# A change to a kernel

A Trainium2 kernel in Tile for eight cores. Each change is traced through the code before it is run; then its result is given, and at the end why.

## The inputs

From the reference program:

~~~python
D_MODEL = 1024
BATCH = 1
SEQ = 256
DEPTH = 2
HEAD_DIM = 64
EPS = 1e-6
A_HEADS = 4
A_PATTERNS = ((128, 1), (512, 4), (2048, 16))
A_BLOCK = 128
ROPE_THETA = 500000.0
ROPE_DIM = HEAD_DIM // 4
R_HEADS = 4
R_QK_DIM = 64
R_V_DIM = 128
R_CHUNK = 128
R_ROPE_THETA = 10000.0
S_CHANNELS = 256
S_GROUP = 16
S_GROUPS = S_CHANNELS // S_GROUP
S_STATE = 64
A_WIDTH = A_HEADS * HEAD_DIM
R_WIDTH = R_HEADS * R_V_DIM
MIX_WIDTH = A_WIDTH + R_WIDTH + S_CHANNELS
IN_SPLITS = (A_WIDTH, A_WIDTH, A_WIDTH, R_HEADS * R_QK_DIM, R_HEADS * R_QK_DIM, R_WIDTH, R_WIDTH, S_CHANNELS)
IN_COLS = sum(IN_SPLITS)
D_FF = 2816
N_EXPERTS = 8
TOP_K = 2
D_FF_EXPERT = 3584
kernel_name = "hybrid_dilated_retention_s5_moe_block"
_drawn_inputs = setup_float32
def setup_float32(seed: int = 0) -> dict:
    key = jax.random.key(0)
    ks = iter(jax.random.split(key, 32))
    f32 = jnp.float32
    L = DEPTH
    NE = (DEPTH + 1) // 2
    NO = DEPTH // 2
    G, P = S_GROUPS, S_STATE
    def nrm(shape, scale):
        return jax.random.normal(next(ks), shape, f32) * scale
    return {
        "x": nrm((BATCH, SEQ, D_MODEL), 1.0),
        "norm1_g": 1.0 + nrm((L, D_MODEL), 0.02),
        "w_in": nrm((L, D_MODEL, IN_COLS), D_MODEL ** -0.5),
        "q_norm_g": 1.0 + nrm((L, HEAD_DIM), 0.02),
        "k_norm_g": 1.0 + nrm((L, HEAD_DIM), 0.02),
        "ret_gn_g": 1.0 + nrm((L, R_WIDTH), 0.02),
        "ssm_a_re": -0.5 + nrm((L, G, P), 0.01),
        "ssm_a_im": jnp.pi * jnp.arange(P, dtype=f32)[None, None, :] + nrm((L, G, P), 0.01),
        "ssm_b_re": nrm((L, G, P, S_GROUP), (2 * S_GROUP) ** -0.5),
        "ssm_b_im": nrm((L, G, P, S_GROUP), (2 * S_GROUP) ** -0.5),
        "ssm_c_re": nrm((L, G, S_GROUP, P), 0.5),
        "ssm_c_im": nrm((L, G, S_GROUP, P), 0.5),
        "ssm_d": nrm((L, S_CHANNELS), 0.5),
        "ssm_log_dt": jax.random.uniform(next(ks), (L, G), f32, math.log(1e-3), math.log(1e-1)),
        "ssm_glu_w": nrm((L, S_CHANNELS, S_CHANNELS), S_CHANNELS ** -0.5),
        "ssm_glu_b": nrm((L, S_CHANNELS), 0.01),
        "w_out": nrm((L, MIX_WIDTH, D_MODEL), MIX_WIDTH ** -0.5),
        "norm2_g": 1.0 + nrm((L, D_MODEL), 0.02),
        "ffn_w_gate": nrm((NE, D_MODEL, D_FF), D_MODEL ** -0.5),
        "ffn_w_up": nrm((NE, D_MODEL, D_FF), D_MODEL ** -0.5),
        "ffn_w_down": nrm((NE, D_FF, D_MODEL), D_FF ** -0.5),
        "moe_router": nrm((NO, D_MODEL, N_EXPERTS), D_MODEL ** -0.5),
        "moe_w_gate": nrm((NO, N_EXPERTS, D_MODEL, D_FF_EXPERT), D_MODEL ** -0.5),
        "moe_w_up": nrm((NO, N_EXPERTS, D_MODEL, D_FF_EXPERT), D_MODEL ** -0.5),
        "moe_w_down": nrm((NO, N_EXPERTS, D_FF_EXPERT, D_MODEL), D_FF_EXPERT ** -0.5),
    }
def setup_float32(seed=0):
    import zlib
    import numpy as np
    out = dict(_drawn_inputs(seed))
    spreads = {}
    factors = {'q_norm_g': 8.0, 'k_norm_g': 8.0, 'ssm_a_re': 39.228, 'ssm_glu_b': 22.123}
    for name, (base, spread) in spreads.items():
        noise = np.random.default_rng([zlib.crc32(name.encode()), seed]).standard_normal(out[name].shape)
        drawn = base * np.exp(spread * noise) if base else spread * noise
        out[name] = jnp.asarray(drawn.astype(out[name].dtype))
    for name, factor in factors.items():
        out[name] = (out[name] * factor).astype(out[name].dtype)
    return out
def setup_inputs():
    return {k: jnp.asarray(v).astype(jnp.bfloat16) for k, v in setup_float32(0).items()}
~~~

## The kernel

This version passes the check below. Parts that the changes do not touch are left out, as marked.

~~~python
import ml_dtypes
import numpy as np
import concourse.bass as bass
from concourse import mybir
BF = mybir.dt.bfloat16
HF = mybir.dt.float16
F32 = mybir.dt.float32
AF = mybir.ActivationFunctionType
OP = mybir.AluOpType
AXX = mybir.AxisListType.X
CORES = ("core_a", "core_b", "hbm")
GROUPS = [list(range(8))]
EPS = 1e-6
NEG = -1e30
W_EARLY = 480 + 256 + 256
W_LATE = 64 + 2
SLOT = 8192
def input_shard_spec():
    return {
        "ssm_a_re": (None, CORES, None),
        "ssm_a_im": (None, CORES, None),
        "ssm_b_re": (None, CORES, None, None),
# ... lines 23 to 35 left out
def rope_table(theta, rot):
    half = rot // 2
    inv = np.power(np.float32(theta), -np.arange(half, dtype=np.float32) * np.float32(2.0) / np.float32(rot))
    ang = np.arange(256, dtype=np.float32)[:, None] * inv[None, :].astype(np.float32)
    c, s = np.cos(ang.astype(np.float64)), np.sin(ang.astype(np.float64))
    return np.concatenate([c, c], 1), np.concatenate([-s, s], 1)
# ... lines 42 to 50 left out
    early = np.zeros((8, 128, W_EARLY), np.float32)
    late = np.zeros((128, W_LATE), np.float32)
# ... lines 53 to 71 left out
def kernel(tc, ins, outs):
    nc = tc.nc
    V, S, G, T = nc.vector, nc.scalar, nc.gpsimd, nc.tensor
    pid = nc.partition_id()
# ... lines 76 to 80 left out
    d_late = nc.inline_tensor(l_np, name="tab_late")
    d_rank = nc.inline_tensor(u_np, name="tab_rank")
    d_time = nc.inline_tensor(t_np, name="tab_time")
    d_eye = nc.inline_tensor(np.eye(128, dtype=np.float32), name="tab_eye")
    SYNC = mybir.DependencyInfo(mybir.DependencyClass.Sync, mybir.DependencyReason.DATA)
    big_cm = tc.sbuf_pool(name="big", bufs=1)
    persist_cm = tc.sbuf_pool(name="persist", bufs=1)
    psum_mm_cm = tc.tile_pool(name="psmm", bufs=4, space=bass.MemoryType.PSUM)
    psum_tp_cm = tc.tile_pool(name="pstp", bufs=2, space=bass.MemoryType.PSUM)
    psum_ac_cm = tc.tile_pool(name="psac", bufs=2, space=bass.MemoryType.PSUM)
    big = big_cm.__enter__()
    persist = persist_cm.__enter__()
    psmm = psum_mm_cm.__enter__()
    pstp = psum_tp_cm.__enter__()
    psac = psum_ac_cm.__enter__()
    def mm_tile(name):
        return psmm.tile([128, 512], F32, name=name, tag="mm")
    def ac_tile(name):
        return psac.tile([128, 512], F32, name=name, tag="ac")
    def at(shape, dt, name, off):
        return big.tile(shape, dt, name=name, tag=name, offset=off)
    h_mine = persist.tile([128, 256], F32, name="h_mine")
    identb = persist.tile([128, 128], BF, name="identb")
    identh = persist.tile([128, 128], HF, name="identh")
    identf = persist.tile([128, 128], F32, name="identf")
    onesf = persist.tile([128, 128], F32, name="onesf")
    gT = persist.tile([128, 40], F32, name="gT")
    gmine = persist.tile([128, 4], F32, name="gmine")
    wr = persist.tile([128, 8], BF, name="wr")
    wrg = persist.tile([128, 8], F32, name="wrg")
    late = persist.tile([128, W_LATE], F32, name="late")
    iot = persist.tile([128, 256], BF, name="iot")
    uxb = persist.tile([128, 2, 256], BF, name="uxb")
    early_cm = tc.sbuf_pool(name="early", bufs=1)
    early = early_cm.__enter__()
    wk_cm = tc.sbuf_pool(name="work", bufs=1)
    wk = wk_cm.__enter__()
    def wt(shape, dt, name, bufs=1):
        return wk.tile(shape, dt, name=name, tag=name, bufs=bufs)
    WIN = 14 * SLOT
    FFO = WIN + 9728
    SECT = [("U", 0, [(2304, 32, pid)]), ("K", 512, [(256, 64, head), (1024, 64, head)]),
# ... lines 123 to 125 left out
    def bulk(dst, src_, throttle=True):
        i = nc.sync.dma_start(out=dst, in_=src_)
        if throttle:
            if len(chain) >= 3:
                tc.add_manual_dep(i.ins, chain[-3].ins.name, SYNC, reason="bulk loads leave the queue to exchanges")
            chain.append(i)
    def load_win(l, before_gate=None):
        wv = ins["w_in"][l].rearrange("(k p) c -> p k c", p=128)
        w = {}
        for nm, off, parts in SECT:
            if nm == "G" and before_gate is not None:
                before_gate()
            wid = sum(p[1] for p in parts)
            w[nm] = at([128, 8, wid], BF, f"win{l}{nm}", WIN + off)
            d = 0
            for base, n, idx in parts:
                bulk(w[nm][:, :, d:d + n], wv[:, :, bass.ds(idx * n + base, n)], l == 1)
                d += n
        return w
    zt = wk.tile([128, 512], BF, name="zt", tag="zh")
    V.memset(zt[:], 0.0)
    one1 = early.tile([128, 1], F32, name="one1")
    V.memset(one1[:], 0.0)
    x_sb = at([128, 2, 1024], BF, "x_sb", 12 * SLOT)
    nc.sync.dma_start(out=x_sb[:], in_=ins["x"][0].rearrange("(t p) d -> p t d", p=128))
    nc.scalar.dma_start(out=identf[:], in_=d_eye[:, :])
    dum0 = early.tile([128, 1], F32, name="dum0")
    with tc.manual_schedule(engines={mybir.EngineType.Activation}):
        S.activation(dum0[:], one1[:], AF.Exp)
    rows = early.tile([20, 128], BF, name="rows")
    rows2 = early.tile([20, 128], BF, name="rows2")
    nc.sync.dma_start(out=rows[0:16, :], in_=ins["norm1_g"][:, :].rearrange("l (k p) -> (l k) p", p=128))
    nc.sync.dma_start(out=rows[16:18, :], in_=ins["ssm_a_re"][:, :, :].rearrange("l g p -> l (g p)"))
    nc.sync.dma_start(out=rows[18:20, :], in_=ins["ssm_a_im"][:, :, :].rearrange("l g p -> l (g p)"))
    ldt = early.tile([128, 2], BF, name="ldt")
    with nc.allow_non_contiguous_dma(reason="per-state parameters"):
        for g in range(2):
            nc.scalar.dma_start(out=ldt[64 * g:64 * g + 64, :],
                                in_=ins["ssm_log_dt"][:, g].partition_broadcast(64))
    ttab = at([128, 256], F32, "ttab", 11 * SLOT)
    nc.scalar.dma_start(out=ttab[:], in_=d_time[:, :])
    tab = early.tile([128, W_EARLY], F32, name="tab")
    def load_tab():
        nc.sync.dma_start(out=tab[:], in_=d_early[bass.ds(pid * 128, 128), :])
    win = [load_win(0, load_tab), None]
    bri = early.tile([128, 2, 2, 16], BF, name="bri")
    nc.sync.dma_start(out=bri[:, :, 0, :], in_=ins["ssm_b_re"][:, :, :, :].rearrange("l g p c -> (g p) l c"))
    nc.sync.dma_start(out=bri[:, :, 1, :], in_=ins["ssm_b_im"][:, :, :, :].rearrange("l g p c -> (g p) l c"))
    cbd = early.tile([32, 2, 2, 128], BF, name="cbd")
    V.memset(cbd[:], 0.0)
    for g in range(2):
        for ri, nm in enumerate(("ssm_c_re", "ssm_c_im")):
            nc.sync.dma_start(out=cbd[16 * g:16 * g + 16, :, ri, 64 * g:64 * g + 64],
                              in_=ins[nm][:, g].rearrange("l c p -> c l p"))
    gq = early.tile([128, 2, 2, 64], BF, name="gq")
    nc.sync.dma_start(out=gq[:, :, 0, :], in_=ins["q_norm_g"][:, :].partition_broadcast(128))
    nc.sync.dma_start(out=gq[:, :, 1, :], in_=ins["k_norm_g"][:, :].partition_broadcast(128))
    nc.sync.dma_start(out=rows2[0:16, :], in_=ins["norm2_g"][:, :].rearrange("l (k p) -> (l k) p", p=128))
    nc.sync.dma_start(out=rows2[16:20, :], in_=ins["ssm_glu_b"][:, :].rearrange("l (k p) -> (l k) p", p=128))
    gng = early.tile([128, 2, 128], BF, name="gng")
    nc.sync.dma_start(out=gng[:], in_=ins["ret_gn_g"][:, bass.ds(head * 128, 128)].partition_broadcast(128))
    dsk = early.tile([128, 2, 32], BF, name="dsk")
    nc.sync.dma_start(out=dsk[:], in_=ins["ssm_d"][:, :].partition_broadcast(128))
    gluw = early.tile([128, 2, 2, 256], BF, name="gluw")
    wo = early.tile([128, 2, 8, 128], BF, name="wo")
    def load_out(l):
        bulk(gluw[:, l], ins["ssm_glu_w"][l].rearrange("(k p) c -> p k c", p=128))
        bulk(wo[:, l], ins["w_out"][l].rearrange("(k p) c -> p k c", p=128))
    load_out(0)
    fg = at([128, 8, 352], BF, "fg", FFO)
    fu = at([128, 8, 352], BF, "fu", FFO + 5632)
    fd = at([128, 3, 1024], BF, "fd", FFO + 11264)
    fact = at([128, 3, 256], HF, "fact", FFO + 17408)
    for kh in range(2):
        ks = slice(4 * kh, 4 * kh + 4)
        bulk(fg[:, ks], ins["ffn_w_gate"][0].rearrange("(k p) c -> p k c", p=128)[:, ks])
        bulk(fu[:, ks], ins["ffn_w_up"][0].rearrange("(k p) c -> p k c", p=128)[:, ks])
    bulk(fd[:, 0:2, :], ins["ffn_w_down"][0, 0:256].rearrange("(k p) c -> p k c", p=128))
    bulk(fd[0:96, 2, :], ins["ffn_w_down"][0, 256:352])
    gv = ins["moe_w_gate"][0, 0].rearrange("(k p) f -> p k f", p=128)
    uv = ins["moe_w_up"][0, 0].rearrange("(k p) f -> p k f", p=128)
    dv = ins["moe_w_down"][0, 0].rearrange("(k p) d -> p k d", p=128)
    def load_gu(nm, view, q, slot):
        t = at([128, 8, 512], BF, f"{nm}{q}", slot * SLOT)
        for kh in range(4):
            bulk(t[:, 2 * kh:2 * kh + 2, :], view[:, 2 * kh:2 * kh + 2, 512 * q:512 * q + 512])
        return t
    def load_d(q, slot):
        t = at([128, 4, 1024], BF, f"d{q}", slot * SLOT)
        for kh in range(4):
            bulk(t[:, kh, :], dv[:, 4 * q + kh, :])
        return t
    V.memset(onesf[:], 1.0)
    mhalf = persist.tile([128, 4], F32, name="mhalf")
    V.memset(mhalf[:], -0.5)
    bbd = early.tile([128, 2, 2, 32], HF, name="bbd")
    V.memset(bbd[:], 0.0)
    BT = early.tile([32, 2, 2, 128], HF, name="BT")
    CT = early.tile([128, 2, 3, 32], HF, name="CT")
    def warm(src_, count):
        n = min(512, src_.shape[-1])
        dps = psac.tile([128, 512], F32, name="warm", tag="ac")
        for _ in range(count):
            T.matmul(dps[:, 0:n], lhsT=src_[:, 0:128], rhs=src_[:, 0:n], start=True, stop=True)
    def rsqrt(dst, src_, eps):
        n = src_.shape[1]
        t = wt([128, n], F32, f"rs_t{n}", 2)
        V.tensor_scalar(out=t[:], in0=src_, scalar1=eps, scalar2=None, op0=OP.add)
        G.tensor_tensor(out=dst, in0=t[:], in1=mhalf[:, 0:n], op=OP.pow)
    def prep_b(l):
        p1 = wt([128, 2, 16], F32, "bbp", 2)
        V.tensor_scalar(out=p1[:, 0, :], in0=bri[:, l, 1, :], scalar1=fim[:, l:l + 1], scalar2=None, op0=OP.mult)
        V.tensor_scalar(out=p1[:, 1, :], in0=bri[:, l, 0, :], scalar1=fim[:, l:l + 1], scalar2=None, op0=OP.mult)
        for g in range(2):
            r = slice(64 * g, 64 * g + 64)
            c = slice(16 * g, 16 * g + 16)
            V.scalar_tensor_tensor(out=bbd[r, l, 0, c], in0=bri[r, l, 0, :], scalar=fre[r, l:l + 1], in1=p1[r, 0, :],
                                   op0=OP.mult, op1=OP.subtract)
            V.scalar_tensor_tensor(out=bbd[r, l, 1, c], in0=bri[r, l, 1, :], scalar=fre[r, l:l + 1], in1=p1[r, 1, :],
                                   op0=OP.mult, op1=OP.add)
        pb = pstp.tile([32, 2, 128], HF, name="pb", tag="tp")
        pc = pstp.tile([128, 2, 32], BF, name="pc", tag="tp")
        for ri in range(2):
            T.transpose(pc[:, ri, :], cbd[:, l, ri, :], identb[0:32, 0:32])
        for ri in range(2):
            T.transpose(pb[:, ri, :], bbd[:, l, ri, :], identh[:])
        return pb, pc
    def prep_c(l, pb, pc):
        V.tensor_copy(BT[:, l], pb[:])
        V.tensor_copy(CT[:, l, 0, :], pc[:, 0, :])
        V.tensor_scalar(out=CT[:, l, 1:3, :], in0=pc[:], scalar1=-1.0, scalar2=None, op0=OP.mult)
    TWO_PI = 6.2831845
    MAGIC = 12582912.0
    sp = {}
    def st(name, shape=(128, 2)):
        sp[name] = early.tile(list(shape), F32, name="s_" + name)
        return sp[name]
    def vtt(o, a, b_, op):
        V.tensor_tensor(out=o, in0=a, in1=b_, op=op)
    def gtt(o, a, b_, op):
        G.tensor_tensor(out=o, in0=a, in1=b_, op=op)
    scn = [0]
    def scr(shape, name, off):
        scn[0] += 1
        return at(shape, F32, f"{name}{scn[0]}", 11 * SLOT + off)
    def frac(dst, src_):
        n = src_.shape[1]
        t = wt([128, n], F32, "frac_t") if n < 16 else scr([128, n], "frac_w", 1024)
        V.tensor_scalar(out=t[:], in0=src_, scalar1=MAGIC, scalar2=MAGIC, op0=OP.add, op1=OP.subtract)
        vtt(dst, src_, t[:], OP.subtract)
    cosT = early.tile([128, 2, 256], F32, name="cosT")
    sinT = early.tile([128, 2, 256], F32, name="sinT")
    def trig(l):
        ang = scr([128, 256], "ang", 2048 + 3072 * l)
        fr = scr([128, 256], "angf", 3072 + 3072 * l)
        V.tensor_scalar(out=ang[:], in0=ttab[:], scalar1=phi[:, l:l + 1], scalar2=None, op0=OP.mult)
        frac(fr[:], ang[:])
        S.activation(sinT[:, l, :], fr[:], AF.Sin, scale=TWO_PI)
        fr2 = scr([128, 256], "angg", 4096 + 3072 * l)
        V.tensor_scalar(out=ang[:], in0=ang[:], scalar1=0.25, scalar2=None, op0=OP.add)
        frac(fr2[:], ang[:])
        S.activation(cosT[:, l, :], fr2[:], AF.Sin, scale=TWO_PI)
# ... lines 288 to 295 left out
    def xtr(k2):
        pst = psmm.tile([128, 2, 256], BF, name="xtp", tag="mm")
        for kk in range(2):
            for b in range(2):
                k = 2 * k2 + kk
                T.transpose(pst[:, kk, 128 * b:128 * b + 128], x_sb[:, b, 128 * k:128 * k + 128], identb[:])
        xps.append(pst)
    xtr(0)
    pt = pstp.tile([128, 20], BF, name="pt", tag="tp")
# ... lines 305 to 318 left out
    def hi(k):
        S.activation(xhi[k][:], xps[k // 2][:, k % 2, :], AF.Copy, scale=gT[:, k:k + 1])
    def rem(k):
        V.scalar_tensor_tensor(out=xlo[k][:], in0=xps[k // 2][:, k % 2, :], scalar=gT[:, k:k + 1], in1=xhi[k][:],
                               op0=OP.mult, op1=OP.subtract)
# ... lines 324 to 334 left out
    V.tensor_scalar(out=th[:], in0=th[:], scalar1=1.0 / (2.0 * np.pi), scalar2=None, op0=OP.mult)
# ... lines 336 to 346 left out
    ssq0 = early.tile([128, 2], F32, name="ssq0")
    junk = at([128, 1024], BF, "junk", 12 * SLOT + 4096)
    for b in range(2):
        S.activation(junk[:], x_sb[:, b, :], AF.Square, scale=1.0 / 32.0, accum_out=ssq0[:, b:b + 1])
    warm(zt, 4)
    r0 = early.tile([128, 2], F32, name="r0")
    trig(0)
    rsqrt(r0[:], ssq0[:], EPS)
    S.activation(dum0[:], one1[:], AF.Tanh)
    prw = st("prw", (128, 4))
    def prep_f(l):
        c, s_, m_ = cosT[:, l, 1:2], sinT[:, l, 1:2], mag[:, l:l + 1]
        q = slice(l, l + 1)
        V.tensor_scalar(out=prw[:, 0:1], in0=c, scalar1=m_, scalar2=-1.0, op0=OP.mult, op1=OP.add)
        vtt(prw[:, 1:2], s_, m_, OP.mult)
        vtt(prw[:, 2:3], prw[:, 1:2], aii[:, q], OP.mult)
        vtt(prw[:, 3:4], prw[:, 0:1], aii[:, q], OP.mult)
        V.scalar_tensor_tensor(out=fre[:, q], in0=prw[:, 0:1], scalar=ari[:, q], in1=prw[:, 2:3], op0=OP.mult, op1=OP.add)
        V.scalar_tensor_tensor(out=fim[:, q], in0=prw[:, 1:2], scalar=ari[:, q], in1=prw[:, 3:4], op0=OP.mult, op1=OP.subtract)
    gtab = early.tile([128, 2, 3, 64], F32, name="gtab")
    gngh = early.tile([128, 2, 128], F32, name="gngh")
    dskf = early.tile([128, 2, 32], F32, name="dskf")
    glubh = early.tile([128, 4], F32, name="glubh")
    def prep_g(l):
        G.tensor_scalar(out=gtab[:, l, 0, :], in0=gq[:, l, 0, :], scalar1=0.125, scalar2=None, op0=OP.mult)
        for sg in (1, 2):
            G.tensor_copy(gtab[:, l, sg, :], gq[:, l, 1, :])
    def prep_m(l):
        G.tensor_scalar(out=gngh[:, l], in0=gng[:, l], scalar1=0.5, scalar2=None, op0=OP.mult)
        G.tensor_copy(dskf[:, l], dsk[:, l])
    def gather(dst, src_, pattern="R p f -> S p R f", **kw):
        with tc.collective(replica_groups=GROUPS, shared_outs=[dst], sems=1) as cc:
            (recv,) = cc.sems
            cc.remote_dma_broadcast_einops(dst, src_, remote_sem=recv, **({"rearrange": pattern} if kw.get("a2a") else {"repeat": pattern}))
            cc.wait_inc(recv, 16, acquire=[dst])
    last_pay = [None]
    def send_h(gcol, name, pool=None, router=None):
        pl = wk if pool is None else pool
        nx = 2 if router is None else 18
        wid = 256 + 2 * nx
        pay = wt([128, 292], HF, "hpay")
        sq = wt([128, 256], F32, "hsq")
        S.activation(sq[:], h_mine[:], AF.Square, scale=1.0 / 32.0)
        V.tensor_scalar(out=pay[:, 0:256], in0=h_mine[:], scalar1=gmine[:, gcol:gcol + 1], scalar2=None, op0=OP.mult)
        ps = psac.tile([128, nx], F32, name="ssqp", tag="ac")
        for b in range(2):
            if router is not None:
                T.matmul(ps[:, 2 + 8 * b:10 + 8 * b], lhsT=h_mine[:, 128 * b:128 * b + 128], rhs=router[:], start=True, stop=True)
        for b in range(2):
            T.matmul(ps[:, b:b + 1], lhsT=sq[:, 128 * b:128 * b + 128], rhs=onesf[:, 0:1], start=True, stop=True)
        sums = pay[:, 256:wid].bitcast(BF)
        V.tensor_copy(sums[:, 0:nx], ps[:])
        last_pay[0] = V.tensor_tensor(out=sums[:, nx:2 * nx], in0=ps[:], in1=sums[:, 0:nx], op=OP.subtract)
        recv = at([128, 8, wid], HF, name, 18 * SLOT) if pool is None else pool.tile([128, 8, wid], HF, name=name)
        gather(recv[:], pay[:, 0:wid])
        warm(pay[:, 0:256], 18)
        ssq = pl.tile([128, nx], F32, name=f"ssq{nx}", tag=f"ssq{nx}")
        V.tensor_reduce(out=ssq[:], in_=recv[:, :, 256:wid].bitcast(BF).rearrange("p s (h b) -> p b s h", h=2), axis=mybir.AxisListType.XY, op=OP.add)
        r = pl.tile([128, 2], F32, name="rstd", tag="rstd")
        rsqrt(r[:], ssq[:, 0:2], EPS)
        if router is not None:
            return recv, r, ssq
        return recv, r
    def mixers(l, xs, rstd, lo):
        w = win[l]
        if l == 0:
            region = region0
        else:
            region = tc.manual_schedule(engines={mybir.EngineType.PE, mybir.EngineType.DVE, mybir.EngineType.Activation})
            region.__enter__()
        rq3 = wt([128, 3], F32, "rq3")
        V.tensor_copy(rq3[:, 0:1], rstd[:, bass.ds(half, 1)])
        V.tensor_copy(rq3[:, 1:3], rstd[:])
        r8 = wt([128, 3], F32, "r8")
        V.tensor_scalar(out=r8[:], in0=rq3[:], scalar1=0.125, scalar2=None, op0=OP.mult)
        def proj(dst, sect, tok, last=True, first=True):
            for k in range(8):
                T.matmul(dst, lhsT=(xs[k][:, tok] if isinstance(xs, list) else xs[:, k, tok]), rhs=w[sect][:, k, :],
                         start=(first and k == 0), stop=(last and k == 7))
        blk = [slice(0, 128), slice(128, 256)]
        mine = bass.ds(half * 128, 128)
        PU = mm_tile("PU")
        for b in range(2):
            proj(PU[:, 32 * b:32 * b + 32], "U", blk[b])
        US = wt([128, 2, 32], HF, "US")
        for b in range(2):
            V.tensor_scalar(out=US[:, b, :], in0=PU[:, 32 * b:32 * b + 32], scalar1=rstd[:, b:b + 1], scalar2=None, op0=OP.mult)
        PK = mm_tile("PK")
        def proj_lo(dst, sect, tok, last=False):
            for k in range(8):
                T.matmul(dst, lhsT=lo[k][:, tok], rhs=w[sect][:, k, 0:64], start=False, stop=(last and k == 7))
        pu = pstp.tile([32, 256], HF, name="pu", tag="tp")
        uT = wt([32, 256], HF, "uT")
        def utr():
            for b in range(2):
                T.transpose(pu[:, 128 * b:128 * b + 128], US[:, b, :], identh[:])
            S.copy(uT[:], pu[:])
        proj(PK[:, 128:256], "K", blk[0], False)
        proj(PK[:, 256:384], "K", blk[1], False, False)
# ... lines 446 to 453 left out
        QK = wt([128, 3, 128], F32, "QK")
# ... lines 455 to 457 left out
        X = mm_tile("X")
        Xv = X[:].rearrange("p (r t) -> p r t", r=2)
        cb = cosT[:, l:l + 1, :].to_broadcast([128, 2, 256])
        sb = sinT[:, l:l + 1, :].to_broadcast([128, 2, 256])
        def xmm():
            for ri in range(2):
                T.matmul(X[:, 256 * ri:256 * ri + 256], lhsT=BT[:, l, ri, :], rhs=uT[:], start=True, stop=True)
        PV = mm_tile("PV")
# ... lines 466 to 469 left out
        QR = wt([128, 3, 128], F32, "QR")
# ... lines 471 to 503 left out
        PG = ac_tile("PG")
        proj(PG[:, 0:128], "G", mine)
        pq = pstp.tile([128, 3, 128], F32, name="pq", tag="tp")
        for sg in range(3):
            T.transpose(pq[:, sg, :], QR[:, sg, :], identf[:])
        QT = wt([128, 3, 128], F32, "QT")
# ... lines 510 to 513 left out
        VA = wt([128, 2, 192], HF, "VA")
# ... lines 515 to 525 left out
        gs = wk.tile([128, 2, 256], F32, name="gs", tag="xb")
# ... lines 527 to 530 left out
        SR = mm_tile("SR")
        SA = mm_tile("SA")
# ... lines 533 to 540 left out
        OR = ac_tile("OR")
# ... lines 542 to 544 left out
        V.tensor_reduce(out=nm[:], in_=sc[:], axis=AXX, op=OP.max, negate=True)
# ... lines 546 to 549 left out
        V.bn_stats(out=bs[:], in_=OR[:, 0:128])
        mv = wt([128, 2], F32, "mv")
        V.bn_aggr(out=mv[:], in_=bs[:])
# ... lines 553 to 556 left out
        Y = mm_tile("Yssm")
# ... lines 558 to 562 left out
        pp = pstp.tile([128, 2, 128], HF, name="pp", tag="tp")
        for b in range(2):
            T.transpose(pp[:, b, :], pe[:, 128 * b:128 * b + 128], identh[:])
        peT = wt([128, 2, 128], HF, "peT")
        S.copy(peT[:], pp[:])
        yn = wt([128, 128], F32, "yn")
        yr = wt([128, 128], HF, "yr")
        py = pstp.tile([128, 128], HF, name="py", tag="tp")
        y = wt([128, 64], F32, "ys")
        y2 = wt([128, 64], F32, "ys2")
        ty = wt([128, 64], F32, "tys")
        V.scalar_tensor_tensor(out=y[:], in0=Y[:, 0:64], scalar=1.0 / 16.0, in1=sk[:].rearrange("p b c -> p (b c)"),
                               op0=OP.mult, op1=OP.add)
        V.tensor_scalar(out=yn[:], in0=OR[:, 0:128], scalar1=mv[:, 0:1], scalar2=rg[:], op0=OP.subtract, op1=OP.mult)
# ... lines 577 to 579 left out
        V.tensor_scalar(out=y2[:], in0=y2[:], scalar1=0.044715, scalar2=1.0, op0=OP.mult, op1=OP.add)
        V.reciprocal(ls[:], ls[:])
        vtt(y2[:], y2[:], y[:], OP.mult)
        S.activation(ty[:], y2[:], AF.Tanh, scale=float(np.sqrt(2.0 / np.pi)))
        S.copy(pay[:, 0:128], py[:])
        V.tensor_scalar(out=y[:], in0=y[:], scalar1=0.5, scalar2=None, op0=OP.mult)
        OA = mm_tile("OA")
        for b in range(2):
            T.matmul(OA[:, 0:64], lhsT=peT[:, b, :], rhs=VA[:, b, 0:64], start=(b == 0), stop=(b == 1))
        V.tensor_scalar(out=pay[:, 128:192], in0=OA[:, 0:64], scalar1=ls[:], scalar2=None, op0=OP.mult)
        V.scalar_tensor_tensor(out=pay[:, 192:256], in0=ty[:], scalar=1.0, in1=y[:], op0=OP.add, op1=OP.mult)
        if l == 0:
            pxm = pstp.tile([128, 2, 128], BF, name="pxm", tag="tp")
            for b in range(2):
                T.transpose(pxm[:, b, :], x_sb[:, b, bass.ds(pid * 128, 128)], identb[:])
            V.tensor_copy(h_mine[:], pxm[:].rearrange("p b t -> p (b t)"))
            pt2 = pstp.tile([128, 20], BF, name="pt2", tag="tp")
            T.transpose(pt2[:], rows2[:], identb[0:20, 0:20])
            V.tensor_copy(gT[:, 16:36], pt2[:])
            for n in range(4):
                V.tensor_copy(gmine[:, n:n + 1], gT[:, bass.ds(pid + 8 * n, 1)])
            V.tensor_scalar(out=glubh[:], in0=gT[:, 32:36], scalar1=0.5, scalar2=None, op0=OP.mult)
        if l == 0:
            trig(1)
            S.activation(dum0[:], one1[:], AF.Tanh)
            prep_f(1)
            prep_c(1, *prep_b(1))
            prep_g(1)
            prep_m(1)
        region.__exit__(None, None, None)
        R = at([128, 8, 256], HF, f"mrecv{l}", 18 * SLOT)
        gather(R[:], pay[:])
        warm(pay, 18)
        pz = pstp.tile([128, 2, 2, 128], HF, name="pz", tag="tp")
        pa = pstp.tile([128, 2, 2, 128], HF, name="pa", tag="tp")
        zc = wt([128, 2, 256], HF, "zc")
        ac = wt([128, 2, 256], HF, "ac_")
        for b in range(2):
            V.tensor_copy(zc[:, b, :].rearrange("p (s c) -> p s c", s=8), R[:, :, 192 + 32 * b:224 + 32 * b])
            S.copy(ac[:, b, :].rearrange("p (s c) -> p s c", s=4), R[:].rearrange("p (s b) c -> p s b c", b=2)[:, :, b, 128:192])
        for m in range(2):
            for b in range(2):
# ... lines 622 to 627 left out
        aT = wt([128, 2, 256], HF, "aT")
        S.copy(aT[:], pa[:].rearrange("p m b t -> p m (b t)"))
        GL = mm_tile("GL")
        for m in range(2):
            for k in range(2):
                T.matmul(GL[:, 256 * m:256 * m + 256], lhsT=gluw[:, l, k, 128 * m:128 * m + 128], rhs=zT[:, k, :],
                         start=(k == 0), stop=(k == 1))
        tgl = wk.tile([128, 2, 256], F32, name="tgl", tag="xa")
        for m in range(2):
            S.activation(tgl[:, m, :], GL[:, 256 * m:256 * m + 256], AF.Tanh, scale=0.5, bias=glubh[:, 2 * l + m:2 * l + m + 1])
        yc = wt([128, 2, 256], HF, "yc")
        zh = wt([128, 2, 256], HF, "zh")
        V.tensor_scalar(out=zh[:], in0=zT[:], scalar1=0.5, scalar2=None, op0=OP.mult)
        for m in range(2):
            V.scalar_tensor_tensor(out=yc[:, m], in0=tgl[:, m], scalar=1.0, in1=zh[:, m], op0=OP.add, op1=OP.mult)
        HO = ac_tile("HO")
        for hh in range(4):
            T.matmul(HO[:, 0:256], lhsT=wo[:, l, 2 + hh, :], rhs=R[:, 2 * hh:2 * hh + 2, 0:128], start=(hh == 0), stop=False)
        for m in range(2):
            T.matmul(HO[:, 0:256], lhsT=wo[:, l, m, :], rhs=aT[:, m, :], start=False, stop=False)
        for m in range(2):
            T.matmul(HO[:, 0:256], lhsT=wo[:, l, 6 + m, :], rhs=yc[:, m, :], start=False, stop=(m == 1))
        vtt(h_mine[:], h_mine[:], HO[:, 0:256], OP.add)
    def ffn():
        R, r = send_h(2, "hr_f")
        rb = wk.tile([128, 256], F32, name="rb", tag="hsq")
        with tc.manual_schedule(engines={mybir.EngineType.PE}):
            dg = wk.tile([128, 2, 128], F32, name="dg", tag="sc")
            for b in range(2):
                V.tensor_scalar(out=dg[:, b, :], in0=identf[:], scalar1=r[:, b:b + 1], scalar2=None, op0=OP.mult)
            GUS = []
            for f in range(3):
                n = 96 if f == 2 else 128
                GU = mm_tile("GU")
                GUS.append(GU)
                for wi, wm in enumerate((fg, fu)):
                    for k in range(8):
                        T.matmul(GU[0:n, 256 * wi:256 * wi + 256], lhsT=wm[:, k, 128 * f:128 * f + n], rhs=R[:, k, 0:256],
                                 start=(k == 0), stop=(k == 7))
                if f == 0:
                    RB = ac_tile("RB")
                    for b in range(2):
                        T.matmul(RB[:, 128 * b:128 * b + 128], lhsT=onesf[:], rhs=dg[:, b, :], start=True, stop=True)
                    V.tensor_copy(rb[:], RB[:, 0:256])
        for f in range(3):
            n = 96 if f == 2 else 128
            GU = GUS[f]
            a = wk.tile([128, 2, 256], F32, name="fa", tag=("xa", "xb")[f % 2])
            vtt(a[0:n], GU[0:n].rearrange("p (w t) -> p w t", w=2), rb[0:n].unsqueeze(1).to_broadcast([n, 2, 256]), OP.mult)
            tz = at([128, 256], F32, f"ftz{f}", FFO + 18944 + 1024 * (f % 2))
            S.activation(tz[0:n], a[0:n, 0, :], AF.Tanh, scale=0.5)
            V.scalar_tensor_tensor(out=tz[0:n], in0=tz[0:n], scalar=1.0, in1=a[0:n, 0, :], op0=OP.add, op1=OP.mult)
            V.scalar_tensor_tensor(out=fact[0:n, f, :], in0=tz[0:n], scalar=0.5, in1=a[0:n, 1, :], op0=OP.mult, op1=OP.mult)
        snd = at([128, 8, 256], HF, "fsnd", 12 * SLOT)
        Ds = [mm_tile("D") for _ in range(4)]
        for f in range(3):
            n = 96 if f == 2 else 128
            for m in range(8):
                T.matmul(Ds[m // 2][:, 256 * (m % 2):256 * (m % 2) + 256], lhsT=fd[0:n, f, 128 * m:128 * m + 128], rhs=fact[0:n, f, :],
                         start=(f == 0 and m % 2 == 0), stop=(f == 2 and m % 2 == 1))
        for m2 in range(4):
            (S.copy if m2 % 2 else V.tensor_copy)(snd[:, 2 * m2:2 * m2 + 2, :], Ds[m2][:].rearrange("p (m t) -> p m t", m=2))
        rc = at([128, 8, 256], HF, "frcv", 12 * SLOT + 4096)
        gather(rc[:], snd[:], "R p S f -> S p R f", a2a=True)
        warm(snd[:, 7, :], 18)
        A = ac_tile("Fsum")
        for s_ in range(8):
            T.matmul(A[:, 0:256], lhsT=identh[:], rhs=rc[:, s_, :], start=(s_ == 0), stop=(s_ == 7))
        vtt(h_mine[:], h_mine[:], A[:, 0:256], OP.add)
    wg, wu, wd = [None] * 7, [None] * 7, [None] * 7
    mixers(0, xhi, r0, xlo)
    bulk(wr[:], ins["moe_router"][0][bass.ds(pid * 128, 128), :])
    bulk(late[:], d_late[:, :])
    bulk(uxb[:], d_rank[0:256, :].rearrange("(b p) t -> p b t", p=128))
    bulk(iot[:], d_rank[256:384, :])
    for q in range(6):
        wg[q] = load_gu("g", gv, q, 2 * q)
        if q == 1:
            win[1] = load_win(1)
            load_out(1)
        wu[q] = load_gu("u", uv, q, 2 * q + 1)
    ffn()
    wg[6] = load_gu("g", gv, 6, 12)
    wu[6] = load_gu("u", uv, 6, 13)
    wd[2] = load_d(2, 16)
    wd[3] = load_d(3, 17)
    R1, r1 = send_h(1, "hr_1")
    mixers(1, R1[:, :, 0:256], r1, None)
    wd[0] = load_d(0, 14)
    wd[1] = load_d(1, 15)
    V.tensor_scalar(out=wrg[:], in0=wr[:], scalar1=gmine[:, 3:4], scalar2=None, op0=OP.mult)
    R2p, r2, lgs = send_h(3, "hr_2", persist, router=wrg)
    GUT = [mm_tile(f"MGU{i}") for i in range(4)]
    with tc.issue_after(last_pay[0].ins):
        for g_ in GUT:
            V.memset(g_[:], 0.0)
    r2p = r2
# ... lines 725 to 727 left out
    with tc.sbuf_pool(name="moe", bufs=1, reuse_waits="tile") as mo:
        wd[4] = mo.tile([128, 4, 1024], BF, name="d4")
        for kh in range(2):
            bulk(wd[4][:, 2 * kh:2 * kh + 2, :], dv[:, 16 + 2 * kh:18 + 2 * kh, :])
        htok = mo.tile([128, 2, 1024], BF, name="htok", tag="htok")
        rreg = tc.manual_schedule(engines={mybir.EngineType.PE, mybir.EngineType.DVE})
        rreg.__enter__()
        for b in range(2):
            for kh in range(2):
                ph = pstp.tile([128, 512], HF, name="ph", tag="tp")
                for kk in range(4):
                    T.transpose(ph[:, 128 * kk:128 * kk + 128], R2p[:, 4 * kh + kk, 128 * b:128 * b + 128], identh[:])
                S.activation(htok[:, b, 512 * kh:512 * kh + 512], ph[:], AF.Copy, scale=r2p[:, b:b + 1])
            warm(R2p[:, b, 0:256], 6 if b == 0 else 3)
        lg = mo.tile([128, 2, 8], F32, name="lg")
        c1 = mo.tile([128, 2, 8, 8], F32, name="c1")
        c2 = mo.tile([128, 2, 8, 8], F32, name="c2")
        tri = late[:, 0:64].rearrange("p (e j) -> p e j", e=8)
        for b in range(2):
            ljb = lu[:, b, :].unsqueeze(1).to_broadcast([128, 8, 8])
# ... lines 748 to 752 left out
        rank = mo.tile([128, 2, 8], F32, name="rank")
        V.tensor_reduce(out=rank[:], in_=c1[:], axis=AXX, op=OP.add)
        selb = mo.tile([128, 2, 8], BF, name="selb")
        V.tensor_scalar(out=selb[:], in0=rank[:], scalar1=1.5, scalar2=None, op0=OP.is_lt)
        selm = mo.tile([128, 2], BF, name="selm")
        V.tensor_copy(selm[:].unsqueeze(2), selb[:, :, bass.ds(pid, 1)])
        onesb = mo.tile([128, 1], BF, name="onesb")
        V.memset(onesb[:], 1.0)
        PX = psac.tile([128, 2], F32, name="PX", tag="ac")
# ... lines 762 to 764 left out
        CN = psac.tile([1, 1], F32, name="CN", tag="ac")
        for b in range(2):
            T.matmul(CN[:], lhsT=selm[:, b:b + 1], rhs=onesb[:], start=(b == 0), stop=(b == 1))
        px = mo.tile([128, 2], F32, name="px")
        V.tensor_copy(px[:], PX[:])
        cnt = mo.tile([1, 1], mybir.dt.int32, name="cnt")
        V.tensor_scalar(out=cnt[:], in0=CN[:], scalar1=1.0, scalar2=None, op0=OP.max)
# ... lines 772 to 775 left out
        gm = mo.tile([128, 2, 256], BF, name="gm")
        for b in range(2):
            V.tensor_scalar(out=gm[:, b, :], in0=iot[:], scalar1=px[:, b:b + 1], scalar2=None, op0=OP.is_equal)
        def dyn(ap):
            return ap.shape_from_register(sreg)
        rreg.__exit__(None, None, None)
        for b in range(2):
            V.tensor_scalar(out=lg[:, b, :], in0=lu[:, b, :], scalar1=r2p[:, b:b + 1], scalar2=None, op0=OP.mult)
        m1 = mo.tile([128, 2], F32, name="m1")
        V.tensor_reduce(out=m1[:], in_=lg[:], axis=AXX, op=OP.max)
        ex = mo.tile([128, 2, 8], F32, name="ex")
        vtt(ex[:], lg[:], m1[:].unsqueeze(2).to_broadcast([128, 2, 8]), OP.subtract)
        S.activation(ex[:], ex[:], AF.Exp)
        dum = mo.tile([128, 2], F32, name="dum")
        S.activation(dum[:], ex[:, :, 0], AF.Silu)
        xg = mo.tile([128, 8, 256], BF, name="xg", tag="xg")
# ... lines 792 to 798 left out
        oneh = mo.tile([128, 8, 2, 256], BF, name="oneh")
        sbc = mo.tile([128, 2, 8, 128], BF, name="sbc", tag="htok")
        for b in range(2):
            G.tensor_copy(sbc[:, b], selb[:, b, :].unsqueeze(2).to_broadcast([128, 8, 128]))
        def onehot(e):
            PR = psac.tile([128, 256], F32, name="PR", tag="ac")
            for b in range(2):
                T.matmul(PR[:], lhsT=sbc[:, b, e, :], rhs=uxb[:, b, :], start=(b == 0), stop=(b == 1))
            prb = mo.tile([128, 256], BF, name="prb", tag="prb", bufs=2)
            S.copy(prb[:], PR[:])
            for sb in range(2):
                V.tensor_scalar(out=oneh[:, e, sb, :], in0=prb[:], scalar1=late[:, 64 + sb:65 + sb], scalar2=None, op0=OP.is_equal)
        gc = mo.tile([128, 2], F32, name="gc")
        def gates():
            vtt(ex[:], ex[:], selb[:], OP.mult)
            dn = mo.tile([128, 2], F32, name="dn")
# ... lines 815 to 817 left out
            gate_m = mo.tile([128, 2], F32, name="gate_m")
            V.tensor_copy(gate_m[:].unsqueeze(2), ex[:, :, bass.ds(pid, 1)])
            gh = mo.tile([128, 2, 2], BF, name="gh")
            V.tensor_copy(gh[:, 0, :], gate_m[:])
            vtt(gh[:, 1, :], gate_m[:], gh[:, 0, :], OP.subtract)
            GC = psac.tile([128, 2], F32, name="GC", tag="ac")
            for sb in range(2):
                for n, (b, hl) in enumerate(((0, 0), (1, 0), (0, 1), (1, 1))):
                    T.matmul(GC[:, sb:sb + 1], lhsT=gm[:, b, 128 * sb:128 * sb + 128], rhs=gh[:, hl, b:b + 1], start=(n == 0), stop=(n == 3))
            V.tensor_copy(gc[:], GC[:])
        act = mo.tile([128, 28, 256], BF, name="act")
        for q in range(7):
            for f4 in range(4):
                f = 4 * q + f4
                GU = GUT[f % 4]
                for wi, wm in enumerate((wg[q], wu[q])):
                    for k in range(8):
                        T.matmul(dyn(GU[:, 256 * wi:256 * wi + 256]), lhsT=wm[:, k, 128 * f4:128 * f4 + 128], rhs=dyn(xg[:, k, :]),
                                 start=(k == 0), stop=(k == 7))
                sg = mo.tile([128, 256], F32, name="sg", tag="sg", bufs=2)
                S.activation(sg[:], GU[:, 0:256], AF.Silu)
                vtt(act[:, f, :], sg[:], GU[:, 256:512], OP.mult)
                if f == 5:
                    gates()
            if q < 2:
                wd[5 + q] = load_d(5 + q, q)
        ys = mo.tile([128, 8, 2, 128], BF, name="ysnd")
        def finish(m, yT):
            pyt = pstp.tile([128, 2, 128], BF, name="pyt", tag="tp")
            for sb in range(2):
                T.transpose(pyt[:, sb, :], yT[:, 128 * sb:128 * sb + 128], identb[:])
            for sb in range(2):
                V.tensor_scalar(out=ys[:, m, sb, :], in0=pyt[:, sb, :], scalar1=gc[:, sb:sb + 1], scalar2=None, op0=OP.mult)
        prev = None
        for m in range(8):
            YD = GUT[m % 4]
            for f in range(28):
                T.matmul(dyn(YD[:, 0:256]), lhsT=wd[f // 4][:, f % 4, 128 * m:128 * m + 128], rhs=dyn(act[:, f, :]),
                         start=(f == 0), stop=(f == 27))
            yT = mo.tile([128, 256], BF, name="yT", tag="yT", bufs=2)
            S.copy(yT[:], YD[:, 0:256])
            if prev is not None:
                finish(*prev)
            prev = (m, yT)
        finish(*prev)
        for e in range(8):
            onehot(e)
        yr_ = mo.tile([128, 8, 256], BF, name="yrcv", tag="xg")
        gather(yr_[:], ys[:].rearrange("p s b d -> p s (b d)"), "R p S f -> S p R f", a2a=True)
        fr = mo.tile([128, 2, 8, 128], BF, name="fr", tag="htok")
        ov = out[0].rearrange("(b p) (r d) -> b p r d", p=128, r=8)
        for b in range(2):
            fo = mo.tile([128, 128], BF, name=f"fo{b}")
            FO = ac_tile("FO")
            T.matmul(FO[:, 0:128], lhsT=h_mine[:, 128 * b:128 * b + 128], rhs=identf[:], start=True, stop=False)
            for e in range(8):
                for sb in range(2):
                    T.matmul(FO[:, 0:128], lhsT=oneh[:, e, sb, 128 * b:128 * b + 128], rhs=yr_[:, e, 128 * sb:128 * sb + 128],
                             start=False, stop=(e == 7 and sb == 1))
            V.tensor_copy(fo[:], FO[:, 0:128])
            gather(fr[:, b], fo[:])
            (nc.sync if b else nc.scalar).dma_start(out=ov[b], in_=fr[:, b])
    for cm in (psum_ac_cm, psum_tp_cm, psum_mm_cm, persist_cm, big_cm):
        cm.__exit__(None, None, None)
~~~

## The check

Each version is built for the chip and then run in the instruction-level simulator with its race detector on. The run must end, and the outputs must be finite and agree with the reference within bounds. A version can fail by a data race, a semaphore race, a deadlock, NaN or inf, wrong values, a read of memory that it has not written, or a refusal by the build. The simulator fills memory that was never written with NaN and refuses most reads of bytes that still belong to an earlier tile. Tile gives a tile its slot at its first write; tiles of one tag take their slots in the order in which the code first writes them, while other ready work may be reordered; a deadlock over slots is found when the kernel is built. The race detector takes semaphore waits and drains, with what follows from them, as order. Queue order serves between TensorE's matmuls and transposes, except in the row-tile case below; on another engine it does not order a compute instruction's write after an earlier compute instruction's read, whatever the distance. It also counts as data races, when nothing orders them, two engines on one PSUM bank and 32-partition quadrant, reads included; two matmuls from different row tiles of one tiling mode into one bank and quadrant; and two Pool instructions in which different Q7 cores both read or both write the same 16 partitions, the cores being counted from each operand's start partition. A wait on an engine's compute instruction covers its earlier compute instructions. Most reads of SBUF or PSUM bytes last written under another tensor's name are refused, padding included.

## Change 1, to the kernel above

~~~diff
--- before.py
+++ after.py
@@ -171,35 +171,41 @@
     bri = early.tile([128, 2, 2, 16], BF, name="bri")
     nc.sync.dma_start(out=bri[:, :, 0, :], in_=ins["ssm_b_re"][:, :, :, :].rearrange("l g p c -> (g p) l c"))
     nc.sync.dma_start(out=bri[:, :, 1, :], in_=ins["ssm_b_im"][:, :, :, :].rearrange("l g p c -> (g p) l c"))
+    gq = early.tile([128, 2, 2, 64], BF, name="gq")
+    nc.sync.dma_start(out=gq[:, :, 0, :], in_=ins["q_norm_g"][:, :].partition_broadcast(128))
+    nc.sync.dma_start(out=gq[:, :, 1, :], in_=ins["k_norm_g"][:, :].partition_broadcast(128))
+    gluw = early.tile([128, 2, 2, 256], BF, name="gluw")
+    wo = early.tile([128, 2, 8, 128], BF, name="wo")
+    def load_out(l):
+        bulk(gluw[:, l], ins["ssm_glu_w"][l].rearrange("(k p) c -> p k c", p=128), l == 1)
+        bulk(wo[:, l], ins["w_out"][l].rearrange("(k p) c -> p k c", p=128), l == 1)
     cbd = early.tile([32, 2, 2, 128], BF, name="cbd")
     V.memset(cbd[:], 0.0)
     for g in range(2):
         for ri, nm in enumerate(("ssm_c_re", "ssm_c_im")):
             nc.sync.dma_start(out=cbd[16 * g:16 * g + 16, :, ri, 64 * g:64 * g + 64],
                               in_=ins[nm][:, g].rearrange("l c p -> c l p"))
-    gq = early.tile([128, 2, 2, 64], BF, name="gq")
-    nc.sync.dma_start(out=gq[:, :, 0, :], in_=ins["q_norm_g"][:, :].partition_broadcast(128))
-    nc.sync.dma_start(out=gq[:, :, 1, :], in_=ins["k_norm_g"][:, :].partition_broadcast(128))
+    load_out(0)
+    fg = at([128, 8, 352], BF, "fg", FFO)
+    fu = at([128, 8, 352], BF, "fu", FFO + 5632)
+    fd = at([128, 3, 1024], BF, "fd", FFO + 11264)
+    fact = at([128, 3, 256], HF, "fact", FFO + 17408)
+    def load_gu_ffn(kh):
+        ks = slice(4 * kh, 4 * kh + 4)
+        bulk(fg[:, ks], ins["ffn_w_gate"][0].rearrange("(k p) c -> p k c", p=128)[:, ks], False)
+        bulk(fu[:, ks], ins["ffn_w_up"][0].rearrange("(k p) c -> p k c", p=128)[:, ks], False)
     nc.sync.dma_start(out=rows2[0:16, :], in_=ins["norm2_g"][:, :].rearrange("l (k p) -> (l k) p", p=128))
     nc.sync.dma_start(out=rows2[16:20, :], in_=ins["ssm_glu_b"][:, :].rearrange("l (k p) -> (l k) p", p=128))
     gng = early.tile([128, 2, 128], BF, name="gng")
     nc.sync.dma_start(out=gng[:], in_=ins["ret_gn_g"][:, bass.ds(head * 128, 128)].partition_broadcast(128))
     dsk = early.tile([128, 2, 32], BF, name="dsk")
     nc.sync.dma_start(out=dsk[:], in_=ins["ssm_d"][:, :].partition_broadcast(128))
-    gluw = early.tile([128, 2, 2, 256], BF, name="gluw")
-    wo = early.tile([128, 2, 8, 128], BF, name="wo")
-    def load_out(l):
-        bulk(gluw[:, l], ins["ssm_glu_w"][l].rearrange("(k p) c -> p k c", p=128))
-        bulk(wo[:, l], ins["w_out"][l].rearrange("(k p) c -> p k c", p=128))
-    load_out(0)
-    fg = at([128, 8, 352], BF, "fg", FFO)
-    fu = at([128, 8, 352], BF, "fu", FFO + 5632)
-    fd = at([128, 3, 1024], BF, "fd", FFO + 11264)
-    fact = at([128, 3, 256], HF, "fact", FFO + 17408)
-    for kh in range(2):
-        ks = slice(4 * kh, 4 * kh + 4)
-        bulk(fg[:, ks], ins["ffn_w_gate"][0].rearrange("(k p) c -> p k c", p=128)[:, ks])
-        bulk(fu[:, ks], ins["ffn_w_up"][0].rearrange("(k p) c -> p k c", p=128)[:, ks])
+    load_gu_ffn(0)
+    nc.sync.dma_start(out=wr[:], in_=ins["moe_router"][0][bass.ds(pid * 128, 128), :])
+    nc.sync.dma_start(out=late[:], in_=d_late[:, :])
+    nc.sync.dma_start(out=uxb[:], in_=d_rank[0:256, :].rearrange("(b p) t -> p b t", p=128))
+    nc.sync.dma_start(out=iot[:], in_=d_rank[256:384, :])
+    load_gu_ffn(1)
     bulk(fd[:, 0:2, :], ins["ffn_w_down"][0, 0:256].rearrange("(k p) c -> p k c", p=128))
     bulk(fd[0:96, 2, :], ins["ffn_w_down"][0, 256:352])
     gv = ins["moe_w_gate"][0, 0].rearrange("(k p) f -> p k f", p=128)
@@ -380,7 +386,7 @@
             cc.remote_dma_broadcast_einops(dst, src_, remote_sem=recv, **({"rearrange": pattern} if kw.get("a2a") else {"repeat": pattern}))
             cc.wait_inc(recv, 16, acquire=[dst])
     last_pay = [None]
-    def send_h(gcol, name, pool=None, router=None):
+    def send_h(gcol, name, pool=None, router=None, meanwhile=None):
         pl = wk if pool is None else pool
         nx = 2 if router is None else 18
         wid = 256 + 2 * nx
@@ -400,6 +406,9 @@
         recv = at([128, 8, wid], HF, name, 18 * SLOT) if pool is None else pool.tile([128, 8, wid], HF, name=name)
         gather(recv[:], pay[:, 0:wid])
         warm(pay[:, 0:256], 18)
+        if meanwhile is not None:
+            with tc.issue_after(last_pay[0].ins):
+                meanwhile()
         ssq = pl.tile([128, nx], F32, name=f"ssq{nx}", tag=f"ssq{nx}")
         V.tensor_reduce(out=ssq[:], in_=recv[:, :, 256:wid].bitcast(BF).rearrange("p s (h b) -> p b s h", h=2), axis=mybir.AxisListType.XY, op=OP.add)
         r = pl.tile([128, 2], F32, name="rstd", tag="rstd")
@@ -599,13 +608,6 @@
             for n in range(4):
                 V.tensor_copy(gmine[:, n:n + 1], gT[:, bass.ds(pid + 8 * n, 1)])
             V.tensor_scalar(out=glubh[:], in0=gT[:, 32:36], scalar1=0.5, scalar2=None, op0=OP.mult)
-        if l == 0:
-            trig(1)
-            S.activation(dum0[:], one1[:], AF.Tanh)
-            prep_f(1)
-            prep_c(1, *prep_b(1))
-            prep_g(1)
-            prep_m(1)
         region.__exit__(None, None, None)
         R = at([128, 8, 256], HF, f"mrecv{l}", 18 * SLOT)
         gather(R[:], pay[:])
@@ -649,7 +651,10 @@
             T.matmul(HO[:, 0:256], lhsT=wo[:, l, 6 + m, :], rhs=yc[:, m, :], start=False, stop=(m == 1))
         vtt(h_mine[:], h_mine[:], HO[:, 0:256], OP.add)
     def ffn():
-        R, r = send_h(2, "hr_f")
+        def trig1():
+            trig(1)
+            S.activation(dum0[:], one1[:], AF.Tanh)
+        R, r = send_h(2, "hr_f", meanwhile=trig1)
         rb = wk.tile([128, 256], F32, name="rb", tag="hsq")
         with tc.manual_schedule(engines={mybir.EngineType.PE}):
             dg = wk.tile([128, 2, 128], F32, name="dg", tag="sc")
@@ -690,23 +695,25 @@
         rc = at([128, 8, 256], HF, "frcv", 12 * SLOT + 4096)
         gather(rc[:], snd[:], "R p S f -> S p R f", a2a=True)
         warm(snd[:, 7, :], 18)
+        prep_f(1)
+        prep_c(1, *prep_b(1))
+        prep_g(1)
+        prep_m(1)
         A = ac_tile("Fsum")
         for s_ in range(8):
             T.matmul(A[:, 0:256], lhsT=identh[:], rhs=rc[:, s_, :], start=(s_ == 0), stop=(s_ == 7))
         vtt(h_mine[:], h_mine[:], A[:, 0:256], OP.add)
     wg, wu, wd = [None] * 7, [None] * 7, [None] * 7
     mixers(0, xhi, r0, xlo)
-    bulk(wr[:], ins["moe_router"][0][bass.ds(pid * 128, 128), :])
-    bulk(late[:], d_late[:, :])
-    bulk(uxb[:], d_rank[0:256, :].rearrange("(b p) t -> p b t", p=128))
-    bulk(iot[:], d_rank[256:384, :])
-    for q in range(6):
+    for q in range(5):
         wg[q] = load_gu("g", gv, q, 2 * q)
         if q == 1:
             win[1] = load_win(1)
             load_out(1)
         wu[q] = load_gu("u", uv, q, 2 * q + 1)
     ffn()
+    wg[5] = load_gu("g", gv, 5, 10)
+    wu[5] = load_gu("u", uv, 5, 11)
     wg[6] = load_gu("g", gv, 6, 12)
     wu[6] = load_gu("u", uv, 6, 13)
     wd[2] = load_d(2, 16)
@@ -842,30 +849,42 @@
             if q < 2:
                 wd[5 + q] = load_d(5 + q, q)
         ys = mo.tile([128, 8, 2, 128], BF, name="ysnd")
-        def finish(m, yT):
-            pyt = pstp.tile([128, 2, 128], BF, name="pyt", tag="tp")
+        def down(f, m, first, last):
+            T.matmul(dyn(GUT[m // 2][:, 256 * (m % 2):256 * (m % 2) + 256]), lhsT=wd[f // 4][:, f % 4, 128 * m:128 * m + 128],
+                     rhs=dyn(act[:, f, :]), start=first and m % 2 == 0, stop=last and m % 2 == 1)
+        for n, q in enumerate((2, 3, 0, 1, 4, 5)):
+            for f4 in range(4):
+                for m in range(8):
+                    down(4 * q + f4, m, n == 0 and f4 == 0, False)
+            for e in ((), (0, 1), (2, 3), (4, 5), (6,), (7,))[n]:
+                onehot(e)
+        yTs = []
+        def finish(j):
+            pyt = pstp.tile([128, 2, 2, 128], BF, name="pyt", tag="tp")
+            for mm in range(2):
+                for sb in range(2):
+                    T.transpose(pyt[:, sb, mm, :], yTs[j][:, mm, 128 * sb:128 * sb + 128], identb[:])
             for sb in range(2):
-                T.transpose(pyt[:, sb, :], yT[:, 128 * sb:128 * sb + 128], identb[:])
-            for sb in range(2):
-                V.tensor_scalar(out=ys[:, m, sb, :], in0=pyt[:, sb, :], scalar1=gc[:, sb:sb + 1], scalar2=None, op0=OP.mult)
-        prev = None
-        for m in range(8):
-            YD = GUT[m % 4]
-            for f in range(28):
-                T.matmul(dyn(YD[:, 0:256]), lhsT=wd[f // 4][:, f % 4, 128 * m:128 * m + 128], rhs=dyn(act[:, f, :]),
-                         start=(f == 0), stop=(f == 27))
-            yT = mo.tile([128, 256], BF, name="yT", tag="yT", bufs=2)
-            S.copy(yT[:], YD[:, 0:256])
-            if prev is not None:
-                finish(*prev)
-            prev = (m, yT)
-        finish(*prev)
-        for e in range(8):
-            onehot(e)
+                if sb:
+                    S.activation(ys[:, 2 * j:2 * j + 2, sb, :], pyt[:, sb], AF.Copy, scale=gc[:, sb:sb + 1])
+                else:
+                    V.tensor_scalar(out=ys[:, 2 * j:2 * j + 2, sb, :], in0=pyt[:, sb], scalar1=gc[:, sb:sb + 1], scalar2=None, op0=OP.mult)
+        for j in range(4):
+            for m in (2 * j, 2 * j + 1):
+                for f4 in range(4):
+                    down(24 + f4, m, False, f4 == 3)
+            yT = mo.tile([128, 2, 256], BF, name="yT", tag="yT", bufs=2)
+            yTs.append(yT)
+            (V.tensor_copy if j % 2 else S.copy)(yT[:], GUT[j][:].rearrange("p (m t) -> p m t", m=2))
+            if j:
+                finish(j - 1)
+        finish(3)
         yr_ = mo.tile([128, 8, 256], BF, name="yrcv", tag="xg")
         gather(yr_[:], ys[:].rearrange("p s b d -> p s (b d)"), "R p S f -> S p R f", a2a=True)
+        warm(ys[:, 7].rearrange("p b d -> p (b d)"), 18)
         fr = mo.tile([128, 2, 8, 128], BF, name="fr", tag="htok")
         ov = out[0].rearrange("(b p) (r d) -> b p r d", p=128, r=8)
+        fos = []
         for b in range(2):
             fo = mo.tile([128, 128], BF, name=f"fo{b}")
             FO = ac_tile("FO")
@@ -874,8 +893,14 @@
                 for sb in range(2):
                     T.matmul(FO[:, 0:128], lhsT=oneh[:, e, sb, 128 * b:128 * b + 128], rhs=yr_[:, e, 128 * sb:128 * sb + 128],
                              start=False, stop=(e == 7 and sb == 1))
-            V.tensor_copy(fo[:], FO[:, 0:128])
-            gather(fr[:, b], fo[:])
+            (S.copy if b else V.tensor_copy)(fo[:], FO[:, 0:128])
+            fos.append(fo)
+        with tc.collective(replica_groups=GROUPS, shared_outs=[fr[:, 0], fr[:, 1]], sems=2) as cc:
+            for b in range(2):
+                cc.remote_dma_broadcast_einops(fr[:, b], fos[b][:], remote_sem=cc.sems[b], repeat="R p f -> S p R f")
+            for b in range(2):
+                cc.wait_inc(cc.sems[b], 16, acquire=[fr[:, b]])
+        for b in range(2):
             (nc.sync if b else nc.scalar).dma_start(out=ov[b], in_=fr[:, b])
     for cm in (psum_ac_cm, psum_tp_cm, psum_mm_cm, persist_cm, big_cm):
         cm.__exit__(None, None, None)
~~~

### Trace

1. The hunks in order.
 - Load order: `gq`, `gluw`, `wo`, `fg`, `fu` and `fd` are reordered. `load_out(0)` and the `fg`/`fu` loads leave the throttle chain. `wr`, `late`, `uxb` and `iot` load early on `nc.sync`.
 - `send_h` gains `meanwhile`, run under `tc.issue_after(last_pay[0].ins)`.
 - `mixers(0)` loses the layer-1 parameter work. `trig(1)` goes into ffn's `send_h`, and `prep_f/b/c/g/m(1)` go after ffn's second gather (tag `tp`).
 - Loads `g5`/`u5` (slots 10, 11) move behind `ffn()`.
 - The down projection becomes f-outer, with two m per bank of `GUT`. `onehot` interleaves (tag `ac`). `yT` doubles and `pyt` covers two m.
 - A `warm` is added, and the last two gathers become one collective with two semaphores.

2. The chain. `bulk` appends only when throttled, and the dependency needs `len(chain) >= 3`. The chain now starts with the two `fd` loads, then g0's four pieces: g0 piece 1 waits for nothing, and piece 2 (length 3) waits on `chain[-3]`, the first `fd` load. Each dependency points to an earlier DMA. `load_out(1)` passes `l == 1`, so it is still throttled. The loads write disjoint places: `fg` at FFO, `fu` at FFO+5632 (8·352·2 = 5632), `fd` at FFO+11264. No wait is lost, because readers wait for the loads through their tiles.

3. Early persistent loads. `wr`, `late`, `uxb` and `iot` are allocated at the top in `persist`, and `d_late`/`d_rank` are created before them. Their shapes are the old ones. Each is written under its own name before any reader (`wrg`, `tri`, `onehot`, `gm`).

4. Does `ttab` survive until the moved `trig(1)`? It sits at 11·8192, bytes 0 to 1023 of slot 11. The loop is now `range(5)`: q=0 fills slots 0, 1; q=2 fills 4, 5; q=4 fills 8, 9. Nothing printed there reaches slot 11. `u5` into slot 11 is written after `ffn()` in the code. With l=1 the scratch lies at 5120, 6144 and 7168, each 1024 long, ending at 8192, and `frac_w` lies at 1024. All are inside slot 11, and `u5` waits for their release. `x_sb`, `snd` and `rc` are in slot 12. The move of `u5` is exactly what keeps this legal.

5. Could that wait close a cycle? `u5` waits for `trig(1)`, whose DVE part is queued behind `last_pay`. That is before `meanwhile` in the code and depends on `h_mine` and the PSUM sums, not on loads of g5 or later. ffn needs `fg`, `fu` and `fd`, loaded much earlier. `trig` needs `phi`, made before `trig(0)`. No edge returns to `u5`.

6. Consumers of the layer-1 parameters. `prep_f(1)` reads `cosT[:, 1, 1:2]` and `sinT`, written by `trig(1)` earlier in ffn. `prep_b(1)` reads `fre`/`fim` column 1 after `prep_f(1)`. `prep_c` writes `BT[:, 1]` and `CT[:, 1]`, and `prep_g` and `prep_m` write their l=1 parts. Their first printed readers are in `mixers(1)`, called after `ffn()`. `early` and `wk` are still in use there. Tag `tp` has two slots: `pz` and `pa` have been read by then, `pc` and `pb` take the slots and are read by `prep_c`. The code outside the manual region keeps its tile dependencies.

7. Coverage of the down sum. n runs over q = 2,3,0,1,4,5: f = 8..15, 0..7, 16..23. The tail adds 24..27. That is 28 terms, each once. `wd[5]` and `wd[6]` are loaded at q=0 and q=1 into slots 0 and 1, as before. `act` is complete before `down` by program order and dependencies.

8. Accumulation bits. First trip: f=8, m=0, `start` true on `GUT[0][:, 0:256]`. m=1, `start` false on columns 256..511. Does m=1 add to the stale gate/up product? The Trainium skill's PSUM page says that a `first_mm` matmul clears the bits of the whole 2 KiB bank over the quadrants written. Output is 128 partitions, so all four quadrants clear and m=1 overwrites. m=2 starts `GUT[1]`, and m=6 and 7 use `GUT[3]`. Middle trip, f=0, n=2: no start, all bits set, adds. Tail j=3: m=6 then m=7, `stop` on m=7, f4=3. The same page says `last_mm` has no effect, so on the chip the missing stop for even m does no harm. Order of m=0 before m=1 in one bank: Tile gives two TensorE accesses to one bank queue order, and all use full row tiles.

9. Columns past the routed count. `dyn` limits writes to `sreg` columns. The `GUT` tiles were memset to 0 over all 512 columns, and clearing bits leaves data. Each half's tail columns are thus still 0 when `yT` copies the whole bank. No NaN enters.

10. The output stage. `yT` is [128,2,256] with two slots: j=2 needs the slot of j=0, whose last reads are in `finish(0)`, written at j=1. No cycle. `pyt` is 2·2·128·2 = 1024 bytes, one bank. `ys[:, 2j:2j+2, sb, :]` and `pyt[:, sb]` are both [128,2,128]. ACT and DVE both read `pyt`: the skill counts reads against reads on a bank as a collision, but Tile serialises two engines on one bank of one tensor, so this closes. `gc` is fp32 [128,1], legal as a scale, and written in `gates()` at f=5.

11. Tag `ac`: GC, then eight PR, `warm`, FO, FO on two slots. Each PR is released by `S.copy(prb...)`, and `warm` has no reader. `onehot` covers e = 0..7 once. `sbc` is last read there, then `fr` takes its `htok` slot.

12. SBUF total. `big` ends at 147456 + 8·260·2 = 151616. Printed `persist` tiles, padded to 32: 9472, `hr_2` (4672) included. Printed `mo` tiles: d4 8192, htok 4096, xg 4096, oneh 8192, act 14336, sg 2048, ysnd 4096, yT 2048, gm, c1, c2 and prb 3072, the rest 1056, together 51232. Sum 212320 against about 208 KiB (224 KiB less the 16 KiB scratch). The margin is about 500 bytes after a growth of 1024. Tiles in left-out lines are not visible; small per-token ones of 32 or 64 bytes would fit.

13. The last collective. `shared_outs` lists both halves, each broadcast has its own `cc.sems[b]`, and each wait is 16 on its own semaphore with its half acquired. Increments of the two cannot be confused. `fos` both exist before it, and the out DMAs follow the acquires. The added `warm` only reads `ys`, which the gather also only reads.

14. Weighing. No fault follows from the printed lines. The riskiest new access is the odd-m accumulate without start beside stale gate/up sums. It is closed by `start=first and m % 2 == 0`, which clears the whole bank first. The remaining doubt is the SBUF margin of about 500 bytes. The forecast is a pass.

Verdict before the run: it passes the check (chance of passing: 83 in 100).

### Result

The version passed the check.

## Why change 1 passed

A near version deadlocked:

~~~text
concourse.bass_interp.DeadlockException: Deadlock detected!
Tile u5_747 (needed by I-748, InstDMACopy from kernel.py::127) is waiting for a slot of tag 'u5' (without tag= or offset=, a tile's tag is its name) of pool 'big' (bufs=1); live tiles on the bytes of that tag's free slots: ttab_154.
Tile mrecv1_1242 (needed by I-1243, InstRemoteDMABroadcastHostgenTriggerAnt from kernel.py::384) is waiting for a slot of tag 'mrecv1' (without tag= or offset=, a tile's tag is its name) of pool 'big' (bufs=1); live tiles on the bytes of that tag's free slots: hr_1_1008.
[cut]
~~~

From that version to this one:

~~~diff
--- before.py
+++ after.py
@@ -706,5 +706,5 @@
     wg, wu, wd = [None] * 7, [None] * 7, [None] * 7
     mixers(0, xhi, r0, xlo)
-    for q in range(6):
+    for q in range(5):
         wg[q] = load_gu("g", gv, q, 2 * q)
         if q == 1:
@@ -713,4 +713,6 @@
         wu[q] = load_gu("u", uv, q, 2 * q + 1)
     ffn()
+    wg[5] = load_gu("g", gv, 5, 10)
+    wu[5] = load_gu("u", uv, 5, 11)
     wg[6] = load_gu("g", gv, 6, 12)
     wu[6] = load_gu("u", uv, 6, 13)
~~~

The fragile place is the reuse of slot 11. `ttab` lies at `11 * SLOT`, bytes 0 to 1023, and `trig(1)` reads it. The change moves `trig(1)` from `mixers(0)` into the `send_h` call of `ffn()`. `u5` fills the same 8192 bytes, so it can take them only after that last read of `ttab`. The version places `wu[5] = load_gu("u", uv, 5, 11)` after `ffn()`, and `for q in range(5)` stops at slots 8 and 9.

The near version kept `range(6)`. There `u5` came before `ffn()` in the code, while `ttab` was still to be read by `trig(1)`. The message agrees, though it does not name `trig(1)`: `u5_747` waits, and the live tile is `ttab_154`. The closing edge is not printed; likely it is `trig(1)`'s scratch tiles, which lie in the same slot and come after `u5` in that code. `mrecv1_1242` waiting on `hr_1_1008` is likely a consequence. In the kernel before the change `range(6)` was safe because `trig(1)` ran inside `mixers(0)`, before the loop.

The deciding rule, a tile's slot given at its first write and a slot deadlock found at build, comes from the check and the message. The build stopped there, so the near version never produced a program.

On a chip. No chip run of this version is shown, and a pass in the simulator leaves that open.

The trace in hindsight. The forecast was right. Step 4 decided it: it placed `ttab` and the scratch of `trig(1)` inside slot 11 and said of `u5`, "The move of `u5` is exactly what keeps this legal", which the near version's deadlock confirms. Step 5 then showed no edge back to `u5`. Step 10 gives `gc` as [128,1], which is the slice `gc[:, sb:sb + 1]`, while the tile is [128, 2]. The space sum in step 12 recounts to 212320 of about 208 KiB with about 500 bytes left; its allowance for tiles in left-out lines was a guess, and the pass settles that the build fits. Step 9 rested on `sreg`, whose lines are left out; the pass settles that no NaN appeared. Step 14 ranked the odd-m accumulation above slot 11 as the riskiest access, though step 4 had already closed the latter.

To carry over. When a reader of an early tile is moved later, list every tile first written after it on its bytes; each waits for the moved last read, so check that nothing this read needs waits for such a tile in turn, as scratch of the reader would that overlaps the tile and is first written after it in the code.
